# A change to a kernel

A Trainium2 kernel in raw Bass. Each change is traced through the code before it is run; then its result is given, and at the end why.

## The inputs

From the reference program:

~~~python
D_MODEL = 2048
BATCH = 1
SEQ = 256
DEPTH = 2
N_A_LAYERS = DEPTH // 2
N_B_LAYERS = DEPTH - N_A_LAYERS
MEM_LEN = 256
MEM_HEADS = 4
MEM_HEAD_DIM = 128
MEM_WIDTH = MEM_HEADS * MEM_HEAD_DIM
MIX_WIDTH = D_MODEL
POOL_WIDTH = MIX_WIDTH - MEM_WIDTH
POOL_WINDOWS = (2, 4, 8, 16)
N_POOL_GROUPS = len(POOL_WINDOWS)
POOL_GROUP = POOL_WIDTH // N_POOL_GROUPS
DIFF_HEAD_DIM = 64
DIFF_V_DIM = 2 * DIFF_HEAD_DIM
DIFF_HEADS = POOL_WIDTH // DIFF_V_DIM
DIFF_QK_WIDTH = DIFF_HEADS * DIFF_HEAD_DIM
DIFF_V_WIDTH = DIFF_HEADS * DIFF_V_DIM
KV_WIDTH = 2 * DIFF_QK_WIDTH + DIFF_V_WIDTH
ROPE_THETA = 500000.0
ROPE_DIM = DIFF_HEAD_DIM // 4
D_FF = 4 * D_MODEL
Q_BLOCK = 128
EPS = 1e-6
NEG_INF = -1e30
DEPTH_2 = 1
LRU_WIDTH = D_MODEL
LRU_BLOCKS = 16
LRU_BLOCK_DIM = LRU_WIDTH // LRU_BLOCKS
LRU_C = 8.0
CONV_WIDTH = 4
CONV_LEFT = 2
N_HEADS = 16
N_KV_HEADS = 4
HEAD_DIM = 128
GROUP = N_HEADS // N_KV_HEADS
ATTN_WIDTH = N_HEADS * HEAD_DIM
KV_WIDTH_2 = N_KV_HEADS * HEAD_DIM
def setup_inputs(seed=0):
    out = dict(first_inputs(seed))
    for name, value in second_inputs(seed + 1).items():
        if name != "x":
            out[name + "_2"] = value
    return out
def setup_inputs(seed=0):
    import zlib
    import numpy as np
    out = dict(_drawn_inputs(seed))
    spreads = {}
    factors = {'mix_norm': 5.922,
     'mem_norm': 8.0,
     'mem_q_norm': 8.0,
     'mem_k_norm': 8.0,
     'ffn_norm': 3.266,
     'kv_norm': 6.663,
     'k_norm': 8.0,
     'q_norm': 8.0,
     'subln_norm': 63.282,
     'norm_pre_w_2': 10.231,
     'conv_b_2': 16.898,
     'lru_b_r_2': 64.0,
     'lru_b_i_2': 64.0,
     'attn_sink_2': 200.0,
     'norm_post_w_2': 106.059}
    for name, (base, spread) in spreads.items():
        noise = np.random.default_rng([zlib.crc32(name.encode()), seed]).standard_normal(out[name].shape)
        drawn = base * np.exp(spread * noise) if base else spread * noise
        out[name] = __import__('jax').numpy.asarray(drawn.astype(out[name].dtype))
    for name, factor in factors.items():
        out[name] = (out[name] * factor).astype(out[name].dtype)
    return out
~~~

## The kernel

This version passes the check below. Parts that the changes do not touch are left out, as marked.

~~~python
import itertools
import math
from contextlib import ExitStack
import numpy as np
import concourse.bass as bass
from concourse import mybir
P = 128
TOK = 256
TB = TOK // P
D = 2048
NK = D // P
GW = 512
# ... lines 13 to 24 left out
DH, DK, DV = 12, 64, 128
# ... lines 26 to 53 left out
def at(n):
    assert n > 0
    return n
# ... lines 57 to 68 left out
class Part:
    def __init__(self, pair, stage, j, v):
        self.pair, self.stage, self.j, self.v = pair, stage, j, v
        self.n = None
class Pair:
# ... lines 74 to 78 left out
    def end(self, stage):
        return self.parts[stage, QUARTERS - 1].v
class Schedule:
    def __init__(self):
# ... lines 83 to 90 left out
        self.staged = 0
# ... lines 92 to 97 left out
    def pair_of(self, layer, chunk, src, col, first, last):
        p = len(self.pairs)
        pair = Pair(layer, chunk, src, col, not any(q.layer == layer for q in self.pairs))
        self.pairs.append(pair)
        parts = [(stage, j) for stages in STAGES for j in range(QUARTERS) for stage in stages]
        span = sum(WEIGHT[stage] for stage, _ in parts[1:])
        done = -WEIGHT["p1"]
        for stage, j in parts:
# ... lines 106 to 108 left out
            pair.parts[stage, j] = part
            self.parts.setdefault(v, []).append(part)
        return p
    def number_all(self):
# ... lines 113 to 115 left out
        for v in range(NSLAB * len(self.groups)):
            for part in [None] + self.parts.get(v, []):
# ... lines 118 to 120 left out
                if part is None:
                    of, _, _, _ = self.slab_of(t.g, t.s)
                    pieces = SLAB_K if self.groups[of].pieces else 1
                else:
                    part.n = t.n
                    if part.stage in ("p1", "p6"):
# ... lines 127 to 138 left out
    def at(self, eng, slab, name, *args):
        self.steps[eng].setdefault(slab, []).append((name, args))
# ... lines 141 to 149 left out
    def end(self, g):
        return self.ends.get(g, NSLAB * (g + 1))
    def slab_of(self, g, s):
        if NSLAB * g + s in self.woven:
            return self.woven[NSLAB * g + s]
        return g, self.groups[g].order[s], s == 0, s == NSLAB - 1
    def epilogue(self, g, kind, *args, late=False):
        s = self.end(g)
        self.at("act", s + (2 if late else 1), "epi_" + kind, g, *args)
        self.at("dve", s + (3 if late else 1), "epi_" + kind, g, *args)
    def tail(self, slab_pe, slab_split, source, dst, kt, gain=None, lent=None):
        t = self.tails
        self.tails += 1
        if lent is not None and lent != "sd":
            self.lent[lent + 2] = t + 1
        self.at("pe", slab_pe, "tail", t, source, lent)
        self.at("act", slab_split, "tail", t, dst, kt, gain, lent)
        self.at("dve", slab_split, "tail", t, dst, kt, gain, lent)
        return t
    def turned(self, slab_turn, slab_split, source, dst, kt, gain=None, room="u0"):
        t, n = self.tails, self.turns
        self.tails += 1
        self.turns += 1
        self.last_turn = slab_turn
        self.at("dve", slab_turn, "turn", t, source, room)
        self.at("pool", slab_turn, "shuffle", t, n, room)
        self.at("act", slab_split, "tail", t, dst, kt, gain, ("turned", n, room))
        self.at("dve", slab_split, "tail", t, dst, kt, gain, ("turned", n, room))
        return t
    def heads(self, slab_turn, source, room):
        n = self.turns
        self.turns += 1
        self.at("dve", slab_turn, "turn_heads", n, source, room)
        self.at("pool", slab_turn + 2, "shuffle", None, n, room)
        return n
    def grouped(self, j, p):
        for name, off in (("score", 1), ("pv", 10)):
            self.at("pe", p + off, "att_" + name, j)
        for name, off in (("exp", 4), ("hi", 14)):
            self.at("act", p + off, "att_" + name, j)
        for name, off in (("smx", 4), ("prob", 5), ("turn", 5), ("o", 13), ("lo", 14)):
            self.at("dve", p + off, "att_" + name, j)
        self.at("pool", p + 5, "att_shuffle", j)
    def attention(self, j, p):
        for name, off in (("in", 0), ("score", 1), ("pt", 5), ("pv", 6)):
            self.at("pe", p + off, "att_" + name, j)
        for name, off in (("qk", 3), ("exp", 4), ("pt", 8), ("hi", 9)):
            self.at("act", p + off, "att_" + name, j)
        for name, off in (("smx", 4), ("prob", 5), ("lo", 9)):
            self.at("dve", p + off, "att_" + name, j)
    def roomy(self, j, p):
        for name, off in (("in", 0), ("score", 1), ("pt", 5), ("pv", 7)):
            self.at("pe", p + off, "att_" + name, j)
        for name, off in (("qk", 3), ("exp", 5), ("pt", 8), ("hi", 10)):
            self.at("act", p + off, "att_" + name, j)
        for name, off in (("smx", 4), ("prob", 6), ("lo", 11)):
            self.at("dve", p + off, "att_" + name, j)
    def pair(self, i, p, score, pt):
        for name, at in (("in", p), ("score", score), ("pt", pt)):
            self.at("pe", at, "dif_" + name, i)
        for name, at, *a in (("qk", p + 3), ("exp", score + 4, 0), ("exp", score + 5, 1), ("pt", pt + 3)):
            self.at("act", at, "dif_" + name, i, *a)
        for name, at, a in (("smx", score + 3, 0), ("smx", score + 4, 1), ("prob", score + 5, 0),
                            ("prob", score + 6, 1)):
            self.at("dve", at, "dif_" + name, i, a)
    def quad(self, i, p):
        self.at("pe", p, "dif_pv", i)
        self.at("act", p + 3, "dif_out", i)
    def fed_late(self, g):
        for k, left in ((0, 2), (NSLAB - 4, 1), (NSLAB - 2, 0)):
            self.groups[g].need[k] = [("tail_lo", self.tails - left)]
    def norm(self, what, square, slabs):
        parts = {"q": ("sum", "root", "rope"), "k": ("sum", "root", "scale", "rope"), "mq": ("sum", "root")}
        n = self.norms
        self.norms += 1
        self.at("act", square, "norm_square", *what, n)
        for part, s in zip(parts.get(what[0], ("sum", "root", "scale")), slabs, strict=True):
            self.at("dve", s, "norm_" + part, *what, n)
MEMJ, MEM1J = 0, MH // 2
B2J = MEM1J + MH // 2
NJOB = B2J + H2 // 2
NPAIR = DH // 2
# ... lines 232 to 238 stand in the diff
SUMS = {"p5": 0, "p7": 1, "p3": 2, "p6": 3}
WEIGHT = {"p1": 1, "p2": 1, "p3": 1, "p5": 2, "p6": 2, "p7": 2, "p4": 2}
QUARTERS = NK // 2 // SLAB_K
def plan():
    sc = Schedule()
    S = NSLAB
    g0 = sc.group("w_mem_kv0", 0, 0, 1)
    g1 = sc.group("w_mem_kv0", 0, GW, 1)
    for g, (a, b) in enumerate(((-1, -1), (-1, 0), (0, 2), (2, 4))):
        sc.tail(a, b, ("mem", g), 1, 4 * g, "mem0")
        sc.groups[g0].need[2 * g] = [("tail_lo", g + 1)]
    for i, s in enumerate((3, 5, 6, 7)):
        sc.at("act", s, "x_stat", 0, i)
    sc.at("dve", 8, "x_rstd", 0)
    sc.epilogue(g0, "memk")
    sc.epilogue(g1, "memv")
    for g, (a, b) in enumerate(((7, 9), (9, 11), (12, 14), (15, 17))):
        sc.tail(a, b, ("x0", g), 0, 4 * g, "mix0")
    for i, s in enumerate((10, 12, 13, 15)):
        sc.at("act", s, "x_stat", 1, i)
    sc.at("dve", 18, "x_rstd", 1)
    q = sc.group("w_in0", 0, POOLW, 0)
    sc.groups[q].need[0] = [("tail_lo", sc.tails - 1)]
    sc.groups[q].need[S - 2] = [("tail_lo", sc.tails)]
    sc.at("dve", S * q + 6, "lambda_sums")
    sc.at("act", S * q + 7, "lambda_exps")
    sc.at("dve", S * q + 8, "lambda_done")
    sc.at("dve", S * (q + 5) + 5, "rope_gains")
    sc.at("dve", S * (q + 6) + 7, "softplus", 0)
    sc.at("dve", S * (q + 7), "softplus", 1)
    us = [sc.group("w_in0", 0, GW * i, 0) for i in range(3)]
    sc.epilogue(q, "store", "u", 1, POOLW)
    for i, g in enumerate(us):
        sc.epilogue(g, "store", "u", 1, GW * i)
    sc.norm(("mk", 0, g0), S * g1 + 2, (S * g1 + 3, S * g1 + 4, S * g1 + 5))
    sc.at("pe", S * q + 3, "mk_tp", 0)
    sc.at("act", S * q + 5, "mk_t", 0)
    sc.norm(("mq", 0, q), S * us[0] + 2, (S * us[0] + 3, S * us[0] + 4))
    sc.attention(MEMJ, S * us[0] + 4)
    sc.attention(MEMJ + 1, S * us[1] + 4)
    out0 = us[2] + 1
    sc.info["x0_tail"] = sc.tails
    for i, p in enumerate((S * us[1] + 2, S * us[2] + 2, S * out0 + 2, S * out0 + 6)):
        need = us[(PG * (i + 1) - 1) // GW]
        sc.at("pool", 0, "pool_w", i)
        sc.at("pe", p, "pool_mix", i, need)
        sc.at("act", p + 3, "pool_mid", i)
        sc.at("pe", p + 2, "pool_mm", i)
        sc.at("act", p + 5, "pool_hi", i)
        sc.at("dve", p + 5, "pool_lo", i)
    def project_out(layer, src, dst, rst_ffn, need, woven):
        gs = [sc.group(f"w_out{layer}", 0, GW * i, src) for i in range(4)]
        sc.weave(gs[0], gs[1], woven)
        for n, wanted in need:
            sc.groups[gs[0] + n // S].need[n % S] = [wanted]
        for i, g in enumerate(gs):
            e = sc.end(g)
            sc.epilogue(g, "add", GW * i)
            sc.at("act", e + 2, "x_stat", rst_ffn, i, g)
            if i < 3:
                sc.turned(e + 2, e + (12 if i == 1 else 9), ("x", i, g), dst, 4 * i, f"ffn{layer}", room=f"u{i % 2}")
            else:
                sc.tail(e + 3, e + 5, ("x", i, g), dst, 4 * i, f"ffn{layer}")
        sc.at("dve", S * (gs[3] + 1) + 3, "x_rstd", rst_ffn)
    def seven(layer, chunk, src, col, first, last):
        p = sc.pair_of(layer, chunk, src, col, first, last)
        pair = sc.pairs[p]
        sc.at("act", pair.end("p1") + 5, "part_p1", p)
        sc.at("dve", pair.end("p2") + 5, "part_c11", p)
        sc.at("act", pair.end("p5") + 3, "part_p5", p)
        sc.at("dve", pair.end("p6") + 3, "part_q", p)
        return p
    def drain(p, of, rst, z, kt, turn, split):
        pair = sc.pairs[p]
        add = pair.end("p7") + 3
        if of == "n1":
            add = max(pair.end("p4") + 3, add + 5)
        sc.at("dve", add, "part_" + of, p)
        sc.at("act", add + 2, "relu_" + of, p, rst)
        square = max(add + 2, sc.last_turn + 1)
        sc.at("act", square, "part_square", p, of, sc.staged, sc.tails)
        sc.turned(max(turn, square + 1), split, ("staged", sc.staged), z, kt)
        sc.staged += 1
        if of == "n2":
            sc.at("act", square + 1, "part_p7", p, sc.staged)
    def ffn(layer, rst, a, z, next_rst, next_gain):
        waiting = []
        for c, count in enumerate(PAIRS):
            gs = [sc.group(f"w_ff1{layer}", 0, D * c + GW * i, a) for i in range(2 * count, 4)]
            if c == 0:
                sc.fed_late(gs[0])
                v = S * gs[0]
                for n in range(4):
                    sc.at("dve", v + 8 + n, "sum_full", n, sc.tails)
                for n in range(5):
                    sc.at("dve", v + 12 + n, "sum", n)
                for n in range(4):
                    sc.at("act", v + (13, 14, 16, 17)[n], "sum_hi", layer, n)
                    sc.at("dve", v + (14, 15, 17, 18)[n], "sum_lo", layer, n)
            elif count == 1:
                v = S * gs[0]
                p, = waiting
                drain(p, "n2", rst, z, 0, f + 12, v + 1)
                drain(p, "n1", rst, z, 4, v + 2, v + 9)
            for i, g in enumerate(gs):
                e = S * (g + 1)
                sc.at("act", e + 3, "epi_relu2", g, rst, sc.staged, sc.tails)
                sc.at("act", e + 3, "epi_square", g, sc.tails)
                sc.turned(e + 4, e + 11, ("staged", sc.staged), z, 4 * (2 * count + i))
                sc.staged += 1
            fs = [sc.group(f"w_ff2{layer}", D * c, GW * i, z) for i in range(4)]
            f = S * fs[0]
            sc.weave(fs[0], fs[1], FF2_PAIR if count < 2 else FF2_LATE)
            at_need = ((0, 2), (4, 1), (12, 0)) if count < 2 else ((0, 3), (2, 2), (8, 1), (12, 0))
            for n, left in at_need:
                sc.groups[fs[n // S]].need[n % S] = [("tail_lo", sc.tails - left)]
            more = PAIRS[c + 1] if c < NCHUNK - 1 else 0
            if more == 1:
                waiting = [seven(layer, c + 1, a, 0, f - (11, 14, 2)[count if c else 0], f + 26)]
            elif more == 2:
                sc.weave(fs[2], fs[3], FF2_EVEN)
                first, middle = (f - 21, f + 6) if c else (f - 11, f + 9)
                p = seven(layer, c + 1, a, 0, first, middle - 1)
                q = seven(layer, c + 1, a, 2 * GW, middle, f + 29)
                drain(p, "n2", rst, z, 0, f + 12, f + 23)
                drain(p, "n1", rst, z, 4, f + 24, f + 29)
                drain(q, "n2", rst, z, 8, f + 31, f + 37)
                drain(q, "n1", rst, z, 12, f + 38, f + 44)
            for i, g in enumerate(fs):
                e = sc.end(g)
                if c < NCHUNK - 1:
                    sc.at("dve", e + (1 if i == 0 else 2 if more == 2 and i > 1 else 3), "epi_add", g, GW * i)
                    continue
                sc.epilogue(g, "add", GW * i)
                sc.at("act", e + 2, "x_stat", next_rst, i, g)
                if i < 3:
                    sc.turned(e + 2, e + (12 if i == 1 else 9), ("x", i, g), a, 4 * i, next_gain, room=f"u{i % 2}")
                else:
                    sc.tail(e + 3, e + 5, ("x", i, g), a, 4 * i, next_gain)
        sc.at("dve", S * (fs[3] + 1) + 3, "x_rstd", next_rst)
    project_out(0, 1, 0, 2, need=[(0, ("att_lo", MEMJ + 2)), (4, ("pool_lo", 1)), (5, ("pool_lo", 2)),
                                  (10, ("pool_lo", 3)), (12, ("pool_lo", 4))],
                woven=((6, 7), (0, 1, 2), (3,), (4, 5)))
    ffn(0, 2, 0, 1, 3, None)
    def mixed(w, col, fold, pieces=None):
        return sc.group(w, 0, col, 0, pieces=pieces, fold=fold)
    k0 = mixed("w_kv", 0, "kv", True)
    w = S * k0
    q0 = mixed("w_in1", 0, "mix1", True)
    v0 = mixed("w_kv", 2 * QKW, "kv")
    mq = mixed("w_in1", POOLW, "mix1")
    m0 = sc.group("w_mem_kv1", 0, 0, 1)
    m1 = sc.group("w_mem_kv1", 0, GW, 1)
    k1 = mixed("w_kv", 256, "kv", True)
    q1 = mixed("w_in1", 256, "mix1", True)
    k2 = mixed("w_kv", 512, "kv", True)
    q2 = mixed("w_in1", 512, "mix1", True)
    v1 = mixed("w_kv", 2 * QKW + GW, "kv")
    v2 = mixed("w_kv", 2 * QKW + 2 * GW, "kv")
    sc.info.update(mem=(g0, m0), v=(v0, v1, v2), pv=(None, v1, None))
    sc.fed_late(k0)
    sc.info["head_tail"] = sc.tails
    for i in range(4):
        sc.at("pool", w + (0, 1, 7, 15)[i], "mem_again", i, sc.tails)
        sc.turned(w + 6 + 8 * i, w + 14 + 8 * i, ("mem1", i), 1, 4 * i, "mem1", room="values")
        sc.groups[m0].need[2 * i] = [("tail_lo", sc.tails)]
    for i, (kg, qg, vg) in enumerate(((k0, q0, v0), (k1, q1, v1), (k2, q2, v2))):
        sc.epilogue(kg, "store2", "kv", 3, 256 * i)
        sc.epilogue(qg, "store2", "u", 3, 256 * i)
        sc.epilogue(vg, "store", "kv", 3, 2 * QKW + GW * i)
    sc.epilogue(mq, "store", "u", 3, POOLW)
    sc.epilogue(m0, "memk")
    sc.epilogue(m1, "memv")
    def slabs(*a):
        return [w + i for i in a]
    sc.norm(("k", 0, k0), w + 9, slabs(10, 11, 12, 13))
    sc.norm(("q", 0, q0), w + 17, slabs(18, 19, 20))
    sc.pair(0, w + 21, w + 22, w + 28)
    sc.pair(1, w + 28, w + 30, w + 36)
    sc.norm(("mq", 1, mq), w + 33, slabs(38, 39))
    sc.norm(("mk", 1, m0), w + 41, slabs(42, 43, 44))
    sc.quad(0, w + 38)
    sc.at("pe", w + 46, "mk_tp", 1)
    sc.at("act", w + 49, "mk_t", 1)
    sc.norm(("sub", 0, None), w + 45, slabs(46, 47, 48))
    sc.roomy(MEM1J, w + 48)
    sc.tail(w + 52, w + 54, ("sub", 0), 1, 0, "subln", lent=m1)
    sc.roomy(MEM1J + 1, w + 58)
    sc.norm(("k", 1, k1), w + 60, slabs(61, 62, 64, 65))
    sc.norm(("q", 1, q1), w + 65, slabs(66, 67, 68))
    sc.pair(2, w + 69, w + 70, w + 76)
    sc.norm(("k", 2, k2), w + 76, slabs(77, 78, 79, 80))
    sc.pair(3, w + 76, w + 78, w + 84)
    sc.norm(("q", 2, q2), w + 83, slabs(85, 86, 87))
    sc.pair(4, w + 87, w + 88, w + 93)
    sc.quad(1, w + 90)
    sc.norm(("sub", 1, None), w + 93, slabs(95, 96, 97))
    sc.pair(5, w + 93, w + 95, w + 101)
    sc.tail(w + 98, w + 102, ("sub", 1), 1, 4, "subln", lent="sd")
    sc.quad(2, w + 102)
    sc.norm(("sub", 2, None), w + 105, slabs(106, 106, 106))
    sc.tail(w + 105, w + 108, ("sub", 2), 1, 8, "subln", lent="sd")
    project_out(1, 1, 0, 4, need=[(0, ("att_lo", B2J)), (4, ("tail_lo", sc.tails - 2)),
                                  (8, ("tail_lo", sc.tails - 1)), (12, ("tail_lo", sc.tails))],
                woven=((6, 7), (0, 1), (2, 3), (4, 5)))
    sc.groups[v2 + 1].need[0].append(("dif_o", 2))
    ffn(1, 4, 0, 1, 5, "pre")
    qs = [sc.group("w_in_2", 0, 2 * D + GW * i, 0) for i in range(4)]
    sc.fed_late(qs[0])
# ... lines 448 to 522 left out
def build(nc, A, out):
    f32, f32r = mybir.dt.float32, mybir.dt.float32r
    ALU, ACT, AX = mybir.AluOpType, mybir.ActivationFunctionType, mybir.AxisListType
    sc = plan()
    S = NSLAB
    GALL = len(sc.groups)
    ctx = ExitStack()
    with ctx:
# ... lines 531 to 545 left out
        stage_a, stage_b = sb("stage_a", TB * GW), sb("stage_b", TB * GW)
# ... lines 547 to 604 left out
        def bank(p, stage):
            n = {"p1": 0, "p6": 0, "p4": 0, "p2": 1, "p7": 1, "p5": 2, "p3": 3}[stage]
# ... lines 607 to 646 left out
        names = ("tail_tp", "tail_hi", "tail_lo", "shuffled", "heads_tp", "staged", "x_stat", "rstd_ok", "stage_th",
# ... lines 648 to 660 left out
                 "out_done", "sum_ok", "sum_hi", "sum_lo", "u3_ok", "part_p1", "part_p5", "part_p7", "part_c11", "part_q", "part_n2", "part_n1",
                 "part_relu", "chain_in0", "chain_in1", "chain_in2", "chain_in3",
                 "chain_add")
        sm = {n: sem(n) for n in names}
# ... lines 665 to 711 left out
        def block_of(part, stage):
            k, n = BLOCKS[stage]
            pair = sc.pairs[part.pair]
            row, col = P * (k * NK // 2 + SLAB_K * part.j), D * pair.chunk + pair.col + GW * (1 - n)
            return W[f"w_ff1{pair.layer}"][row:row + SLAB_K * P, col:col + GW].rearrange("(t p) n -> p t n", p=P)
        def summed(part, stage):
            return sm["chain_add"], QUARTERS * (3 * part.pair + CHAIN[stage] - 1) + part.j + 1
        def chained(part, stage):
            if stage == "p1":
                return sm[f"chain_in{part.j}"], 16 * (part.pair + 1)
# ... lines 722 to 726 left out
        def source_ready(eng, src):
# ... lines 728 to 742 left out
            elif kind == "staged":
                eng.wait_ge(sm["staged"], at(src[1] + 1))
# ... lines 745 to 758 left out
        def _(sp):
# ... lines 760 to 770 left out
            def slab(task):
                of, k, _, _ = sc.slab_of(task.g, task.s)
                of = sc.groups[of]
                slot_free(task)
                dst = raw_of(task)
                row = of.row + k * SLAB_K * P
                src = W[of.w][row:row + SLAB_K * P, :]
                if of.pieces:
                    src = src[:, 0:2 * QKW].rearrange("(t p) (m c) -> p t m c", p=P, m=2)
                    dst = dst.rearrange("p (t m c) -> p t m c", t=SLAB_K, m=2)
                    for k in range(SLAB_K):
                        sp.dma_start(dst[:, k], src[:, k, :, of.col:of.col + GW // 2])\
                            .then_inc(ld[task.raw], 16)
                else:
                    sp.dma_start(in_rows(dst), src[:, of.col:of.col + GW].rearrange("(t p) n -> p t n", p=P))\
                        .then_inc(ld[task.raw], 16)
            def part_load(task):
# ... lines 788 to 790 left out
                if part.stage == "p1":
                    pair = sc.pairs[part.pair]
                    if pair.first:
                        sp.wait_ge(sm["sum_lo"], 4 * (pair.layer + 1))
                    else:
                        sp.wait_ge(w_lo, sc.pairs[part.pair - 1].parts["p4", part.j].n + 1)
                    sp.dma_start(in_rows(chain_raw[part.j]), block_of(part, "p1"))\
# ... lines 798 to 819 left out
        def _(pool):
# ... lines 821 to 899 left out
            def shuffle(t, n, room):
# ... lines 901 to 908 left out
                for q in range(4):
                    for d in range(4):
                        to = turned[32 * d:32 * (d + 1), 256 * q:256 * (q + 1)]
                        of = blocks[32 * q:32 * (q + 1), 256 * d:256 * (d + 1)]
                        if t is None:
                            to = in_blocks(turned[32 * d:32 * (d + 1), :])[:, :, q, :]
                            of = of.rearrange("p (n t) -> p n t", t=32)
                        dma(to, of).then_inc(sm["shuffled"], 16)
# ... lines 917 to 924 left out
        def _(act):
# ... lines 926 to 931 left out
            def hi(task, fold=None):
# ... lines 933 to 937 left out
                else:
                    src = raw_of(task)
                    if part and part.stage == "p7":
                        act.wait_ge(sm["u3_ok"], QUARTERS * part.pair + part.j + 1)
# ... lines 942 to 951 left out
            def acc_of(g):
                act.wait_ge(mm, sc.done(sc.end(g)))
# ... lines 954 to 957 left out
            def part_p1(p):
                act.wait_ge(mm, sc.pairs[p].last("p1"))
                if p:
                    act.wait_ge(sm["part_relu"], 2 * p)
                A_(first_c[:], bank(p, "p1"), ACT.Copy).then_inc(sm["part_p1"], 1)
# ... lines 963 to 965 left out
            def part_p7(p, staged):
                act.wait_ge(mm, sc.pairs[p].last("p7"))
                act.wait_ge(sm["staged"], staged)
                A_(stage_a[:, GW:2 * GW], bank(p, "p7"), ACT.Copy).then_inc(sm["part_p7"], 1)
            def relu_n2(p, k):
                act.wait_ge(sm["rstd_ok"], k + 1)
                act.wait_ge(sm["part_n2"], p + 1)
# ... lines 973 to 983 left out
            def part_square(p, of, q, tails):
                act.wait_ge(sm["part_relu"], 2 * p + (1 if of == "n2" else 2))
                act.wait_ge(sm["tail_tp"], tails)
                A_(stage_b[:], stage_a[:], ACT.Square).then_inc(sm["staged"], 1)
            def epi_square(g, tails):
                act.wait_ge(*gout(g))
                act.wait_ge(sm["tail_tp"], at(tails))
                A_(stage_b[:], stage_a[:], ACT.Square).then_inc(sm["staged"], 1)
# ... lines 992 to 1019 left out
            def epi_relu2(g, k, q, tails=None):
                act.wait_ge(sm["rstd_ok"], at(k + 1))
                if at_least_one(q):
                    act.wait_ge(sm["staged"], at(q))
# ... lines 1024 to 1212 left out
            steps = dict(sum_hi=sum_hi, part_p1=part_p1, part_p5=part_p5, part_p7=part_p7, relu_n2=relu_n2, relu_n1=relu_n1, lambda_exps=lambda_exps, norm_square=norm_square, epi_memk=epi_memk, epi_memv=epi_memv,
# ... lines 1214 to 1225 left out
            act.dma_start(ident, A["const"][:, CID:CID + P]).then_inc(sm["ident_in"], 16)
            act.dma_start(par[:], A["par"]).then_inc(sm["par_in"], 16)
            act.dma_start(row[:], A["row"]).then_inc(sm["row_in"], 16)
            act.dma_start(const[:, P:NCON], A["const"][:, P:NCON]).then_inc(sm["con_in"], 16)
            act.wait_ge(sm["par_in"], 16)
            run(-1)
            for task in sc.stream:
                hi(task, None if task.part else sc.groups[task.g].fold)
                if not task.part:
                    run(S * task.g + task.s)
            run(S * GALL + 1)
            for b in range(TB):
                last_half(act, b)
                A_(qk[:, GW * b:GW * (b + 1)], acc[(GALL - 1) % 2][:, GW * b:GW * (b + 1)], ACT.Square,
                   accum_out=fin_ss[:, 4 * b + 3:4 * b + 4]).then_inc(sm["ysq_ok"], 1)
        @block.vector
        def _(dve):
            V = nc.vector
            chain = [0]
            def link(ins):
                chain[0] += 1
                ins.then_inc(sm["dve_step"], 1)
                dve.wait_ge(sm["dve_step"], chain[0])
            def lo(task, fold=None):
                dve.wait_ge(w_hi, task.n + 1)
                if fold is not None:
                    for (t, c), (_, r) in zip(rows_of(task.slot), rows_of(task.raw)):
                        ins = V.scalar_tensor_tensor(out=wlo[:, c], in0=raw[:, r],
                                                     scalar=gain_of(fold, SLAB_K * task.s + t),
                                                     in1=whi[:, c].bitcast(f32), op0=ALU.mult, op1=ALU.subtract)
                    ins.then_inc(w_lo, 1)
                    return
                c = slice(task.slot * SLAB, (task.slot + 1) * SLAB)
                src = chain_raw[task.part.j] if task.part and task.part.stage in CHAIN else raw_of(task)
                V.tensor_tensor(wlo[:, c], src, whi[:, c].bitcast(f32), ALU.subtract).then_inc(w_lo, 1)
            def u3(task):
                dve.wait_ge(ld[task.raw], 16 * task.loads)
                dve.wait_ge(*chained(task.part, "p6"))
                V.tensor_tensor(raw_of(task), chain_raw[task.part.j], raw_of(task), ALU.subtract).then_inc(sm["u3_ok"], 1)
            def chain_sum(task):
                part = task.part
                if part.stage == "p6":
                    task = sc.stream[sc.pairs[part.pair].parts["p3", part.j].n]
                t = chain_raw[part.j]
                dve.wait_ge(ld[task.raw], 16 * task.loads)
                dve.wait_ge(*(chained(part, "p1")))
                V.tensor_tensor(t, t, raw_of(task), ALU.add).then_inc(sm["chain_add"], 1)
            def acc_of(g):
                dve.wait_ge(mm, sc.done(sc.end(g)))
                return acc[g % 2], out_of[g % 2]
            def sum_full(i, tails):
                dve.wait_ge(sm["tail_lo"], tails)
                h, l = (t[:].rearrange("p (k h b n) -> p k h b n", k=2, h=NK // 2, b=TB)[:, i % 2, :, i // 2]
                        for t in sets[0])
                o = chain_raw[i].rearrange("p (h n) -> p h n", h=NK // 2)
                link(V.tensor_tensor(o, h.bitcast(f32), l.bitcast(f32), ALU.add))
            def sum_(n):
                a11, a12, a21, a22 = chain_raw
                if n == 0:
                    ins = V.tensor_tensor(a22, a22, a21, ALU.subtract)
                elif n == 1:
                    ins = V.tensor_tensor(a21, a11, a21, ALU.subtract)
                elif n == 2:
                    link(V.tensor_tensor(a12, a11, a12, ALU.subtract))
                    return
                elif n == 3:
                    ins = V.tensor_tensor(a12, a12, a22, ALU.add)
                else:
                    ins = V.scalar_tensor_tensor(out=a11, in0=a11, scalar=-1.0, in1=a22, op0=ALU.mult,
                                                 op1=ALU.subtract)
                ins.then_inc(sm["sum_ok"], 1)
            def sum_lo(layer, i):
                dve.wait_ge(sm["sum_hi"], 4 * layer + i + 1)
                h, l = sums[i]
                V.tensor_tensor(l[:], chain_raw[3 - i], h[:].bitcast(f32), ALU.subtract).then_inc(sm["sum_lo"], 1)
            def part_c11(p):
                dve.wait_ge(mm, sc.pairs[p].last("p2"))
                dve.wait_ge(sm["part_p1"], p + 1)
                V.tensor_tensor(first_c[:], bank(p, "p2"), first_c[:], ALU.add).then_inc(sm["part_c11"], 1)
            def part_q(p):
                dve.wait_ge(mm, sc.pairs[p].last("p6"))
                dve.wait_ge(sm["part_p5"], p + 1)
                V.tensor_tensor(mixed_c[:], bank(p, "p6"), mixed_c[:], ALU.add).then_inc(sm["part_q"], 1)
            def part_n2(p):
                dve.wait_ge(mm, sc.pairs[p].last("p7"))
                dve.wait_ge(sm["part_q"], p + 1)
                V.tensor_tensor(stage_a[:, 0:GW], bank(p, "p3"), mixed_c[:], ALU.add)
                V.tensor_tensor(stage_a[:, GW:2 * GW], bank(p, "p7"), mixed_c[:], ALU.add).then_inc(sm["part_n2"], 1)
            def part_n1(p):
                dve.wait_ge(mm, sc.pairs[p].last("p4"))
                dve.wait_ge(sm["part_p7"], p + 1)
                t = stage_a[:, GW:2 * GW]
                V.tensor_tensor(t, bank(p, "p4"), t, ALU.add).then_inc(sm["part_n1"], 1)
            def rms(dst, ssq, n, count):
                v, h = small[:, 130:130 + count], small[:, 146:146 + count]
                i32 = mybir.dt.int32
                link(V.tensor_scalar(v, ssq, 1.0 / n, EPS, ALU.mult, ALU.add))
                link(V.tensor_scalar(h.bitcast(i32), v.bitcast(i32), 1, None, ALU.logical_shift_right))
                link(V.tensor_scalar(dst.bitcast(i32), h.bitcast(i32), -1.0, float(0x5F3759DF), ALU.mult,
                                     ALU.add))
                for k in range(3):
                    link(V.tensor_tensor(h, dst, v, ALU.mult))
                    link(V.scalar_tensor_tensor(out=h, in0=h, scalar=-0.5, in1=dst, op0=ALU.mult, op1=ALU.mult))
                    ins = V.scalar_tensor_tensor(out=dst, in0=h, scalar=1.5, in1=dst, op0=ALU.add, op1=ALU.mult)
                    if k < 2:
                        link(ins)
                return ins
            def epi_add(g, col):
                a, done = acc_of(g)
                xs = tokens(x, col, GW, D)
                V.tensor_tensor(xs, two(a), xs, ALU.add).then_inc(done, 1)
            def stage_b_free(tails, stored, merged):
                dve.wait_ge(sm["tail_tp"], at(tails))
                if stored:
                    dve.wait_ge(sm["gate_tp"], at(stored))
                if merged:
                    dve.wait_ge(sm["mg_out"], at(16 * merged))
            def epi_silu(g, n, tails, stored, merged):
                dve.wait_ge(sm["stage_th"], at(n + 1))
                stage_b_free(tails, stored, merged)
                a, done = acc_of(g)
                link(V.tensor_scalar(stage_a[:], stage_a[:], 1.0, None, ALU.add))
                for b in range(TB):
                    c = slice(GW * b, GW * (b + 1))
                    ins = V.scalar_tensor_tensor(out=stage_b[:, c], in0=a[:, c], scalar=half_rstd[:, b:b + 1],
                                                 in1=stage_a[:, c], op0=ALU.mult, op1=ALU.mult)
                ins.then_inc(done, 1)
            def epi_sigm(g, n, tails, stored, merged):
                dve.wait_ge(sm["stage_th"], at(n + 1))
                stage_b_free(tails, stored, merged)
                V.tensor_scalar(stage_b[:], stage_a[:], 0.5, 0.5, ALU.mult, ALU.add).then_inc(out_of[g % 2], 1)
            def epi_proj_a(g, i):
                dve.wait_ge(sm["mg_in"], at(32 * (i + 1)))
                a, done = acc_of(g)
                V.tensor_tensor(stage_a[:], a[:], mkv[:, 0:2 * GW], ALU.mult).then_inc(done, 1)
            def epi_proj_b(g, tails):
                a, done = acc_of(g)
                stage_b_free(tails, 4, 8)
                link(V.tensor_tensor(stage_b[:], a[:], mkv[:, 2 * GW:4 * GW], ALU.mult))
                V.tensor_tensor(stage_b[:], stage_b[:], stage_a[:], ALU.add).then_inc(done, 1)
            def x_rstd(k):
                dve.wait_ge(sm["x_stat"], at(4 * (k + 1)))
                link(V.tensor_reduce(rstd[k], sumsq[k].rearrange("p (b n) -> p b n", b=TB), AX.X, ALU.add))
                if k == 5:
                    link(rms(rstd[k], rstd[k], D, TB))
                    V.tensor_scalar(half_rstd, rstd[k], 0.5, None, ALU.mult).then_inc(sm["rstd_ok"], 1)
                elif k in (2, 4):
                    link(rms(rstd[k], rstd[k], D, TB))
                    V.tensor_scalar(minus_rstd, rstd[k], -1.0, None, ALU.mult).then_inc(sm["rstd_ok"], 1)
                else:
                    rms(rstd[k], rstd[k], D, TB).then_inc(sm["rstd_ok"], 1)
            def tail(t, dst, kt, gain, lent=None):
                tp = tail_bank(lent)
                dve.wait_ge(sm["tail_hi"], at(t + 1))
                if isinstance(lent, tuple) and dst == "ut":
                    for j in (2, 3):
                        o = ut_tiles(kt + j, 1)[:, 0].rearrange("p (b q t) -> p b q t", b=TB, q=4)
                        ins = V.tensor_copy(o, tp[:, TB * j:TB * (j + 1)])
                    ins.then_inc(sm["tail_lo"], 1)
                    return
                if isinstance(lent, tuple) and dst == "gt":
                    V.tensor_copy(in_blocks(gt[:, TOK * (kt + 2):TOK * (kt + 4)]), tp[:, 2 * TB:4 * TB])\
                        .then_inc(sm["tail_lo"], 1)
                    return
                if dst == "ut":
                    V.tensor_copy(ut_tiles(kt + 2, 2), tp[:, 2 * TOK:4 * TOK].rearrange("p (n t) -> p n t", n=2))\
                        .then_inc(sm["tail_lo"], 1)
                    return
                if dst == "gt":
# ... lines 1395 to 1411 left out
            def turn(t, source, room):
# ... lines 1413 to 1727 left out
            steps = dict(sum_full=sum_full, sum=sum_, sum_lo=sum_lo, part_c11=part_c11, part_q=part_q, part_n2=part_n2,
# ... lines 1729 to 1731 left out
                         tail=tail, turn=turn, turn_heads=turn_heads, norm_sum=norm_sum, norm_root=norm_root, norm_scale=norm_scale,
# ... lines 1733 to 1744 left out
            for task in sc.stream:
                lo(task, None if task.part else sc.groups[task.g].fold)
                ahead = sc.stream[task.n + 2] if task.n + 2 < len(sc.stream) else task
                if ahead.part and ahead.part.stage == "p7":
# ... lines 1749 to 1768 left out
        def _(pe):
# ... lines 1770 to 1788 left out
            def slab(task):
                of, k, begins, ends = sc.slab_of(task.g, task.s)
                pe.wait_ge(w_lo, task.n + 1)
                a = acc[of % 2]
                if begins:
                    if of >= 2:
                        pe.wait_ge(out_of[of % 2], of // 2)
                    if of in sc.lent:
                        pe.wait_ge(sm["tail_lo"], sc.lent[of])
                h, l = sets[sc.groups[of].src]
# ... lines 1799 to 1808 left out
            def factor(part, kt):
# ... lines 1810 to 1813 left out
                kt, b = {"p1": (kt, 0), "p2": (NK // 2 + kt, 0), "p4": (NK // 2 + kt, 1)}[part.stage]
                h, l = sets[sc.pairs[part.pair].src]
                c = slice(TOK * kt + P * b, TOK * kt + P * (b + 1))
                return h[:, c], l[:, c]
            def part_slab(task):
                part = task.part
                p, stage = part.pair, part.stage
# ... lines 1821 to 1823 left out
                if part.j == 0:
                    if stage == "p1" and p:
                        pe.wait_ge(sm["part_n2"], p)
                    elif stage == "p5" and p:
                        pe.wait_ge(sm["part_n1"], p)
                    elif stage == "p6":
                        pe.wait_ge(sm["part_p1"], p + 1)
                    elif stage == "p7":
# ... lines 1832 to 1903 left out
            def att_pv(j):
# ... lines 1905 to 1915 left out
                for of, to, c in parts:
                    for k in range(2):
                        v = mkv[:, 2 * GW + GW * k + c:2 * GW + GW * k + c + P]
                        p = pt[:, k, of:to] if j < B2J else qt[:, k]
                        ins = T.matmul(att_bank(j)[:, P * of:P * to], v, p, start=k == 0, stop=k == 1)
# ... lines 1921 to 1936 left out
            def dif_score(i):
# ... lines 1938 to 1944 left out
                for r in range(4):
                    kc = 4 * P + 2 * P * (r // 2)
                    for hh in range(2):
                        of = slice(DK * hh, DK * (hh + 1))
                        ins = T.matmul(causal(pair_score[hh], r), qk[of, P * r:P * (r + 1)],
                                       qk[of, kc:kc + P * (r % 2 + 1)], start=True, stop=True)
# ... lines 1951 to 2091 left out
~~~

## The check

Each version is built for the chip and then run in the instruction-level simulator with its race detector on. The run must end, and the outputs must be finite and agree with the reference within bounds. A version can fail by a data race, a semaphore race, a deadlock, NaN or inf, wrong values, a read of memory that it has not written, or a refusal by the build. The simulator fills memory that was never written with NaN and refuses most reads of bytes that still belong to an earlier tile. The race detector takes semaphore waits and drains, with what follows from them, as order. Queue order serves between TensorE's matmuls and transposes, except in the row-tile case below; on another engine it does not order a compute instruction's write after an earlier compute instruction's read, whatever the distance. It also counts as data races, when nothing orders them, two engines on one PSUM bank and 32-partition quadrant, reads included; two matmuls from different row tiles of one tiling mode into one bank and quadrant; and two Pool instructions in which different Q7 cores both read or both write the same 16 partitions, the cores being counted from each operand's start partition. A wait on an engine's compute instruction covers its earlier compute instructions. Most reads of SBUF or PSUM bytes last written under another tensor's name are refused, padding included.

## Change 1, to the kernel above

~~~diff
--- before.py
+++ after.py
@@ -232,7 +232,7 @@
 FF2_PAIR = ((0, 1, 2, 3, 4, 5), (6, 7))
 FF2_LATE = ((0, 1, 2, 3), (4, 5), (6, 7))
 FF2_EVEN = ((0, 1), (2, 3), (4, 5), (6, 7))
-PAIRS = (0, 1, 1, 1)
+PAIRS = (0, 1, 1, 2)
 STAGES = (("p1",), ("p2",), ("p5",), ("p3", "p6"), ("p7",), ("p4",))
 CHAIN = {"p1": 0, "p5": 1, "p6": 2, "p4": 3}
 BLOCKS = {"p1": (0, 0), "p2": (1, 0), "p5": (0, 1), "p3": (1, 1), "p6": (1, 1), "p7": (0, 0), "p4": (1, 0)}
~~~

### Trace

1. The diff has one hunk. `PAIRS` goes from `(0, 1, 1, 1)` to `(0, 1, 1, 2)`, so chunk 3 of each FFN layer takes both column halves through the seven-product path. Touched: the groups of chunk 3 (`range(2 * count, 4)` becomes empty), the `more` branch in chunk 2, pair numbers (four per layer, not three), the PSUM banks of `bank(p, stage)`, `stage_a`, `stage_b`, room `u0`, z, and the semaphores `part_*`, `staged`, `tail_tp`.

2. Chunk 2 numbers. NK is 16 and QUARTERS `NK // 2 // SLAB_K`; with 8 slabs per group, SLAB_K is 2 and QUARTERS 4. Count is 1, so two groups `gs` cover f-16 to f-1. `more == 2` with c = 2 gives `first, middle = (f - 21, f + 6)`: pair p spans f-21 to f+5 and q spans f+6 to f+29. The earlier pair ended at f_prev+26. Since f = f_prev+48, f-21 is f_prev+27, so pairs do not overlap.

3. Do z writes meet reads by the current second matmul? `sc.weave(fs[2], fs[3], FF2_EVEN)` consumes k tiles 0 to 3 at f+16 to f+19, 4 to 7 by f+23, 8 to 11 by f+27 and 12 to 15 by f+31. Splits fall at f+23, f+29, f+37 and f+44, each scheduled later. ACT's tail, with its waits, is in lines left out.

4. Chunk 3 needs. Its `gs` is empty, so the last four tails are the four drains. `((0, 3), (2, 2), (8, 1), (12, 0))` with `FF2_LATE` reaches tiles 0, 4, 8 and 12 at those slabs. Counts agree.

5. Can PE starve on accumulators? `fs[2]` ends at f+30 and `epi_add` runs at f+32, where the next group on that accumulator begins. DVE needs only products through f+29 for it, already fed. No cycle appears.

6. Bank reuse between pairs: p1 waits `part_n2` of the predecessor and p5 waits `part_n1`. For q, n2 of p comes near f+3 and n1 near f+8, against p1 at f+6 and p5 near f+10. The bank parity line is left out; the waits count by pair number and continue across layers.

7. Room `u0`: last `gs` turn f+4, split f+11; then turns f+12, f+24, f+31, f+38 with splits f+23, f+29, f+37, f+44. Each follows the preceding split.

8. Does `stage_a` stay single-owner? The last group of chunk 2 has e = f, so ACT runs `epi_relu2` and `epi_square` at f+3. The square is `A_(stage_b[:], stage_a[:], ACT.Square)`, and `epi_relu2` by its place before it fills `stage_a`. DVE's matching turn, which waits `staged`, comes at f+4.

9. Place of `part_n2(p)`. Weights through p7 total 36, less 1 is 35; span is 43. Over 26 slabs, 26*35/43 is 21.2. The line computing v is left out; truncation or rounding both give slab f. `add = pair.end("p7") + 3` is then f+3, one slab before the turn. Rounding up would give f+4, behind the turn inserted earlier in that slab.

10. Waits of `part_n2`: `mm` at the last p7, and `part_q`. `part_q` is at about f-2 and follows ACT's `part_p5` near f-9. Neither covers ACT's f+3 steps. Does `lo` at f+3 cover them? Its `w_hi` is raised by ACT's `hi` before `run(f+3)`, so the square follows it. The preceding turn, at f-4, waits only for the first `gs` group. Thus DVE writes `stage_a[:, 0:GW]` and the other half while ACT may fill and read them. The Trainium skill states the engines run independently and synchronize only through semaphores, so list positions order nothing here.

11. Same place in the passing schedule: a single pair spans f-14 to f+26, p7 ends near f+18 and `part_n2` runs near f+21, after the f+4 turn waited on `staged`. For q, `part_n2` is at f+27 and the f+24 turn has waited for p's second square. Only p in chunk 2 is exposed, in both layers.

12. Weighing: space, shapes and counts hold. The open access is DVE's `part_n2` on `stage_a` against ACT's `epi_relu2` and `epi_square`. Unless v rounds up, or DVE runs its steps after the slab's parts, nothing orders them. A data race is forecast, with doubt from the unprinted v line.

Verdict before the run: it fails with a data race (chance of passing: 45 in 100).

### Result

The version failed with a data race.

~~~text
RaceCondition: Single-core race (core 0)
WRITE(stage_a) without proper synchronization with prior op WRITE(stage_a) which is Activation instruction #479, but this WRITE is only synchronized with Activation instructions through #478.
Prior Instruction I-5027 : ACT Activation wait:S[slab_multiplied]>=287 out=[dt.float32@stage_a_set:[[1024, 128], [1, 512]]] in=[dt.float32@acc1_set:[[1024, 128], [1, 512]], 0, dt.float32@small_set+52:[[180, 128], [1, 1]], 0] func=ActivationFunctionType.Relu 
Current Instruction I-9882 : DVE TensorTensor wait:S[part_q]>=3 out=[dt.float32@stage_a_set:[[1024, 128], [1, 512]]] in=[dt.float32@sd_set+512:[[1024, 128], [1, 512]], dt.float32@scan_set:[[512, 128], [1, 512]]] op=AluOpType.add 
~~~

## Trying a fix

Step 10 found this. Current I-9882, waiting `part_q` >= 3, is `part_n2(2)`, at f+3; prior I-5027, Activation #479, is the Relu of `epi_relu2`. Synchronization reaches only #478. `part_n2` must follow the f+4 turn, whose `staged` wait covers Relu and square; `part_n1` already waits `part_p7`.

~~~diff
--- before.py
+++ after.py
@@ -314,4 +314,6 @@
         if of == "n1":
             add = max(pair.end("p4") + 3, add + 5)
+        else:
+            add = max(add, sc.last_turn)
         sc.at("dve", add, "part_" + of, p)
         sc.at("act", add + 2, "relu_" + of, p, rst)
~~~

`last_turn` is f+4 here, and that turn is listed before the drain, so `part_n2` comes behind its `staged` wait. Relu and square of pair p move to f+6 and `part_p7` to f+7, still before `part_n1` at f+8. The p1 of q at f+6 waits for a step at f+4, so no cycle is seen. Other drains keep their slabs. The unprinted bank line and a hidden second fault remain the risk. Chance of passing: 77 in 100.

The patched version passed the check.

The run confirms that the slab move, from f+3 to f+4 behind the turn, is enough; the patched version was not run on a chip. It cures the fault and keeps both pairs. It gives up one slab for `part_n2`, `relu_n2`, the square and `part_p7` of that pair. "must follow the f+4 turn" is too strong: a `staged` wait inside `part_n2` could order it too. That the turn waits rests partly on left-out lines.

## Why change 1 failed

The rule that decides is the check's: between DVE and ACT only waits and drains, with what follows from them, give order. `mm` and `part_q` stand for work issued before ACT's f+3 steps.

Before the change a single pair put `part_n2` near f+21. The f+4 turn, with its wait on `staged`, then came before it in DVE's order.

The Trainium skill's architecture page says engines order only through semaphores and calls unsynced access a real hazard, so a chip could square the wrong contents; not run.

The trace in hindsight. Steps 9 and 10 decided it: the f+3 placement, and the waits that do not reach ACT's f+3 work. Recounted: weights 4+4+8+12+8 = 36, less 1 is 35; total 43; `part_q` near f-2; earlier turn f-4. All agree with the code. Steps 6 and 7 leaned on left-out bank and room lines, and step 10's use of `w_hi` on DVE's loop, whose run call is not printed. The first result settles both doubts of step 12: neither rounding nor DVE's place in the slab put `part_n2` behind the Relu. It bore out step 11's exposed pair for layer 0 only. The patched version sets the same slab rule for both layers, and it passed.

To carry over. When a change moves a pair's steps to other slabs, recompute the slab of each write to a shared staging buffer and find the wait that covers the other engine's last write and read of it. A writer that was ordered only by a neighbouring turn loses that order when it moves ahead of the turn.
